# A change to a kernel

A Trainium2 kernel in Tile. Each change is traced through the code before it is run; then its result is given, and at the end why.

## The inputs

From the reference program:

~~~python
D_MODEL = 1024
BATCH = 1
SEQ = 512
DEPTH = 2
GRID_W = 64
NA_HEADS = 8
NA_HEAD_DIM = 64
NA_WIDTH = NA_HEADS * NA_HEAD_DIM
NA_ROWS = 8
NA_COLS = 16
Q_BLOCK_COLS = 16
KEY_BAND_COLS = Q_BLOCK_COLS + NA_COLS
N_COL_BLOCKS = GRID_W // Q_BLOCK_COLS
F_GROUPS = 4
F_GROUP_DIM = 128
F_WIDTH = F_GROUPS * F_GROUP_DIM
IN_COLS = 3 * NA_WIDTH + F_WIDTH + 2 * D_MODEL
D_FF = 2816
RMS_EPS = 1e-6
kernel_name = "hybrid_na_fnet_macaron_encoder"
_drawn_inputs = setup_inputs
def setup_inputs(seed: int = 0) -> dict:
    key = jax.random.key(seed)
    ks = jax.random.split(key, 20)
    L, D, F = DEPTH, D_MODEL, D_FF
    def w(k, shape, fan_in, mult=1.0):
        return jax.random.normal(k, shape, jnp.float32) * (mult * fan_in ** -0.5)
    def gain(k, shape):
        return 1.0 + 0.05 * jax.random.normal(k, shape, jnp.float32)
    return {
        "x": jax.random.normal(ks[0], (BATCH, SEQ, D), jnp.float32),
        "ffn1_norm": gain(ks[1], (L, D)),
        "ffn1_w_in": w(ks[2], (L, D, 2 * F), D),
        "ffn1_w_out": w(ks[3], (L, F, D), F),
        "mix_norm": gain(ks[4], (L, D)),
        "mix_w_in": w(ks[5], (L, D, IN_COLS), D),
        "mix_gate_bias": 0.1 * jax.random.normal(ks[6], (L, 2, D), jnp.float32),
        "na_rpb": 0.5 * jax.random.normal(ks[7], (L, NA_HEADS, 2 * NA_ROWS - 1, 2 * NA_COLS - 1), jnp.float32),
        "na_w_out": w(ks[8], (L, NA_WIDTH, D), NA_WIDTH),
        "f_w_out": w(ks[9], (L, F_WIDTH, D), F_WIDTH),
        "mix_w_o": w(ks[10], (L, D, D), D),
        "ffn2_norm": gain(ks[11], (L, D)),
        "ffn2_w_in": w(ks[12], (L, D, 2 * F), D),
        "ffn2_w_out": w(ks[13], (L, F, D), F),
        "final_norm": gain(ks[14], (D,)),
    }
def setup_inputs(seed=0):
    import zlib
    import numpy as np
    out = dict(_drawn_inputs(seed))
    spreads = {}
    factors = {'mix_gate_bias': 2.792}
    for name, (base, spread) in spreads.items():
        noise = np.random.default_rng([zlib.crc32(name.encode()), seed]).standard_normal(out[name].shape)
        drawn = base * np.exp(spread * noise) if base else spread * noise
        out[name] = __import__('jax').numpy.asarray(drawn.astype(out[name].dtype))
    for name, factor in factors.items():
        out[name] = (out[name] * factor).astype(out[name].dtype)
    return out
~~~

## The kernel

This version passes the check below. Parts that the changes do not touch are left out, as marked.

~~~python
from contextlib import ExitStack, nullcontext
import numpy as np
import concourse.bass as bass
import concourse.tile as tile
from concourse import mybir
from concourse._compat import with_exitstack
F32 = mybir.dt.float32
F32R = mybir.dt.float32r
BF16 = mybir.dt.bfloat16
I32 = mybir.dt.int32
AF = mybir.ActivationFunctionType
ALU = mybir.AluOpType
AX = mybir.AxisListType
P = 128
D = 1024
T = 512
L = 2
DT = D // P
TB = T // P
FF = 2816
FT = FF // P
ROWS, GW, CB = 8, 64, 8
NH, DH = 8, 64
EPS = 1e-6
NEG = -1.0e30
WARM = 9
AHEAD = 2
ORDER = (1, 5, 2, 6, 7, 3, 4)
FETCH = 8
BAND = (0, 1, 3, 4)
NB = 5
CHUNK = (((0, 1, 10), (2, 3, 4, 5), (6, 7, 8, 9)), ((11, 12, 13), (14, 15, 16, 17), (18, 19, 20, 21)))
PLACE = {f: (h, c, i) for h in range(2) for c in range(3) for i, f in enumerate(CHUNK[h][c])}
def _granules():
    names, at = [], {}
    def put(*key):
        at[key] = len(names)
        names.append(key)
# ... lines 39 to 73 left out
GRAN, GRAN_AT = _granules()
# ... lines 75 to 77 left out
):
    nc = tc.nc
    V, S, G, PE = nc.vector, nc.scalar, nc.gpsimd, nc.tensor
    cp = ctx.enter_context(tc.tile_pool(name="cp", bufs=1))
    sp = ctx.enter_context(tc.tile_pool(name="sp", bufs=1))
    np_ = ctx.enter_context(tc.tile_pool(name="np", bufs=1))
    wp = ctx.enter_context(tc.tile_pool(name="wp", bufs=1))
    kp = ctx.enter_context(tc.tile_pool(name="kp", bufs=1))
    pp = ctx.enter_context(tc.tile_pool(name="pp", bufs=8, space=bass.MemoryType.PSUM))
    dp = ctx.enter_context(tc.tile_pool(name="dp", bufs=2, space=bass.MemoryType.DRAM))
    uid = [0]
    def nm(s):
        uid[0] += 1
        return f"{s}_{uid[0]}"
    def slot(dt=F32, s="k", shape=(4, 256)):
        return kp.tile([P, *shape], dt, tag="k", name=nm(s), bufs=23)
    def hilo(s):
        t = slot(F32R, s, (2, T))
        return t[:, 0, :], t[:, 1, :]
    def bank(s="ps"):
        return pp.tile([P, T], F32, tag="ps", name=nm(s))
    def pair(s="ps"):
        return [bank(s), bank(s)]
    x = cp.tile([P, TB, D], F32, tag="x", name="x")
    gn = cp.tile([P, 6 * DT], F32, tag="gn", name="gn")
    idents = cp.tile([P, 2, P], F32, tag="ident", name="ident")
    ident, mirror = idents[:, 0, :], idents[:, 1, :]
    ones = cp.tile([P, 1], F32, tag="ones", name="ones")
# ... lines 106 to 110 left out
    for _ in range(WARM):
        PE.matmul(pw, warm[:, 0:P], warm, start=True, stop=True)
    class Raw:
        def __init__(self, key, n=1024, plus=None):
            self.key, self.n, self.plus, self.t = key, n, plus, None
        def load(self, parts=1):
            if self.t is None:
                self.t = raw_pool[0](self.n)
                for c in range(0, self.n, self.n // parts):
                    cs = slice(c, c + self.n // parts)
                    nc.sync.dma_start(out=self.t[:, cs], in_=wst[GRAN_AT[self.key]][:, cs])
                if self.plus:
                    G.dma_start(out=self.t, in_=wst[GRAN_AT[self.plus]][:, 0 : self.n], accum_op=ALU.add)
    class Item:
        def __init__(self, raw, add=None, neg=False, stage=0, parts=1, pieces=1, then=None):
            self.raw, self.add, self.neg, self.stage, self.parts = raw, add, neg, stage, parts
            self.pieces, self.then = pieces, then
        def load(self):
            self.raw.load(self.pieces)
            if self.add:
                self.add.load()
        def summed(self):
            if self.add:
                V.tensor_tensor(self.raw.t, self.raw.t, self.add.t, ALU.add)
                self.add = None
        def prep(self, nxt):
            n = self.raw.n
            hi = wp.tile([P, 1024], F32R, tag="whi", name=nm("whi"), bufs=3)[:, 0:n]
            lo = wp.tile([P, 1024], F32R, tag="wlo", name=nm("wlo"), bufs=3)[:, 0:n]
            t = self.raw.t
            self.summed()
            if self.neg:
                S.activation(hi, t, AF.Copy, scale=-1.0)
                self.last = V.scalar_tensor_tensor(lo, t, -1.0, hi.bitcast(F32), ALU.mult, ALU.subtract)
            else:
                for c in range(0, n, n // self.parts):
                    cs = slice(c, c + n // self.parts)
                    S.activation(hi[:, cs], t[:, cs], AF.Copy)
                    if nxt:
                        nxt.summed()
                    self.last = V.tensor_tensor(lo[:, cs], t[:, cs], hi[:, cs].bitcast(F32), ALU.subtract)
            if self.then:
                G.dma_start(out=t, in_=wst[GRAN_AT[self.then]][:, 0:n], accum_op=ALU.add)
            self.out = (hi, lo)
    def stage_items():
        items, st = [], 0
        def add(*a, **k):
            items.append(Item(*a, stage=st, **k))
        def strassen(s, name, idx, sizes, order, dma=False, behind=None):
            def key(q, g):
                return (s, name(q), idx, g) if g < 2 else (s, "h" + q, idx, 0)
            r = {}
            for q, q2 in (("a", None), ("b", None), ("c", "a"), ("d", "c")):
                r[q] = [Raw(key(q, g), n, q2 and key(q2, g)) for g, n in enumerate(sizes)]
            d2 = [Raw(key("d", g), n) for g, n in enumerate(sizes)]
            for m in order:
                for g in range(len(sizes)):
                    a, b, c, d = [r[q][g] for q in "abcd"]
                    if m == 1:
                        add(a, neg=True)
                    elif m == 2:
                        add(b)
                    elif m == 3:
                        add(d, None if dma else b)
                    elif m == 4:
                        add(d2[g])
                    elif m == 5:
                        add(d)
                    elif m == 6:
                        add(d, a, then=b.key if dma else None)
                    else:
                        add(c)
                for key in (behind or {}).get(m, ()):
                    add(Raw(key))
        def out_sizes(c):
            return (1024, 512) if c == 0 else (1024, 1024)
        def ffn(s):
            first = not items
            if first:
                for g in range(4):
                    add(Raw((s, "cl", g)), parts=2 if g < 2 else 1, pieces=2 if g == 0 else 1)
            for j in range(NB):
                order = (1, 2, 5, 6, 7, 3, 4) if first and j == 0 else (1, 5, 6, 2, 7, 3, 4)
                strassen(s, lambda q: q, j, (1024,) * (2 if first or j else 3), order)
            for order in ((1,), (2,), (5, 6, 7, 3), (4,)):
                for c in range(3):
                    strassen(s, lambda q: "o" + q, c, out_sizes(c), order)
        for l in range(L):
            ffn((l, 1))
            st += 1
            s = (l, 0)
            two = (1024, 1024)
            qk = [(s, "qk", g) for g in range(8)]
            strassen(s, lambda q: "u" + q, 0, two, (1, 5, 6, 2, 7, 3, 4), behind={5: qk[0:1], 6: qk[1:2], 2: qk[2:3]})
            for key in qk[3:] + [(s, "f", g) for g in range(4)]:
                add(Raw(key))
            st += 1
            for g in range(2):
                add(Raw((s, "n", 0, g)))
            for i in range(2):
                strassen(s, lambda q: "g" + q, i, two, ORDER, True)
            for g in range(2):
                add(Raw((s, "n", 1, g)))
            strassen(s, lambda q: "w" + q, 0, two, ORDER, True)
            ffn((l, 2))
        return items
    class Stream:
        def __init__(self):
            self.items = stage_items()
            self.pos = self.loaded = self.prepped = 0
            self.stage = 0
        def fetch(self, to):
            n = len(self.items)
            while self.loaded < min(to, n) and self.items[self.loaded].stage <= self.stage:
                self.items[self.loaded].load()
                self.loaded += 1
        def prep(self, to):
            n = len(self.items)
            while self.prepped < min(to, n) and self.items[self.prepped].stage <= self.stage:
                self.fetch(self.prepped + FETCH)
                ahead = self.items[self.prepped + 1 : min(self.prepped + 2, self.loaded)]
                self.items[self.prepped].prep(ahead[0] if ahead else None)
                self.prepped += 1
        def enter(self, stage):
            self.stage = stage
            self.fetch(self.prepped + FETCH)
        def finish_stage(self):
            self.prep(len(self.items))
        def next(self, ahead=AHEAD):
            self.prep(self.pos + 1 + ahead)
            it = self.items[self.pos]
            self.pos += 1
            return it.out
    ws = Stream()
    raw_pool = [None]
    def mm3(ps, lh, ll, rh, rl, start, stop, again=False):
        PE.matmul(ps, lh, rh, start=start, stop=False, skip_group_check=again)
        PE.matmul(ps, lh, rl, start=False, stop=False, skip_group_check=again)
        PE.matmul(ps, ll, rh, start=False, stop=stop, skip_group_check=again)
    def split(hi, lo, src, scale=None):
        if scale is None:
            S.activation(hi, src, AF.Copy)
            V.tensor_tensor(lo, src, hi.bitcast(F32), ALU.subtract)
            return
        S.activation(hi, src, AF.Copy, scale=scale)
        V.scalar_tensor_tensor(lo, src, scale, hi.bitcast(F32), ALU.mult, ALU.subtract)
    def small(s, n=8):
        return sp.tile([P, 8], F32, tag=s, name=nm(s), bufs=2)[:, 0:n]
    def rsqrt(ms, n):
        r, t = small("r", n), small("rt", n)
        V.tensor_single_scalar(t.bitcast(I32), ms.bitcast(I32), 1, ALU.logical_shift_right)
        V.tensor_scalar(r.bitcast(I32), t.bitcast(I32), -1.0, float(0x5F3759DF), ALU.mult, ALU.add)
        for _ in range(3):
            V.tensor_tensor(t, r, r, ALU.mult)
            V.scalar_tensor_tensor(t, t, -0.5, ms, ALU.mult, ALU.mult)
            V.scalar_tensor_tensor(r, t, 1.5, r, ALU.add, ALU.mult)
        return r
    class Norm:
        def __init__(self, idx):
            self.idx = idx
            self.mix = idx % 3 == 1
            self.ssq = small("ssq")
            self.inv = {}
            self.raw = {}
            self.due = []
            self.h = [None, None]
            self.l = [None, None]
        def squares(self, i, j, bs=(0, 1)):
            for tb in [2 * j + b for b in bs]:
                junk = sp.tile([P, T], BF16, tag="junk", name=nm("junk"), bufs=2)
                k = 4 * i + tb
                S.activation(junk, x[:, tb, i * T : (i + 1) * T], AF.Square, accum_out=self.ssq[:, k : k + 1])
        def tiles(self, i):
            if self.h[i] is None:
                self.h[i] = np_.tile([P, 4, T], F32R, tag="xh", name=nm("xh"), bufs=2)
                self.l[i] = np_.tile([P, 4, T], F32R, tag="xl", name=nm("xl"), bufs=2)
        def given(self, i, k, src):
            self.tiles(i)
            g = self.gain(4 * i + k)
            split(self.h[i][:, k, :], self.l[i][:, k, :], src, g)
            for j in range(2):
                if (i, j) not in self.raw:
                    self.raw[i, j] = slot(F32, "xr")
                V.tensor_scalar(self.raw[i, j][:, k, :], src[:, j * 256 : (j + 1) * 256], g, None, ALU.mult)
        def later(self, *quads):
            self.due += quads
        def settle(self):
            while self.due:
                self.quad(*self.due.pop(0))
        def quad(self, i, j):
            self.tiles(i)
            js = slice(j * 256, (j + 1) * 256)
            hq, lq = self.h[i][:, :, js], self.l[i][:, :, js]
            raw = self.raw[i, j] = slot(F32, "xr")
            for k2 in range(2):
                tr = bank("tr").rearrange("p (a b) -> p a b", a=2)
                for k in range(2):
                    d = (4 * i + 2 * k2 + k) * P
                    for b in range(2):
                        PE.transpose(tr[:, k, b * P : (b + 1) * P], x[:, 2 * j + b, d : d + P], ident)
                for k in range(2):
                    kt = 2 * k2 + k
                    S.activation(raw[:, kt, :], tr[:, k, :], AF.Copy, scale=self.gain(4 * i + kt))
            split(hq, lq, raw)
        def gain(self, kt):
            c = self.idx * DT + kt
            return gn[:, c : c + 1]
        def terms(self, tb):
            e, f = small("e", 1), small("ef", 1)
            V.tensor_scalar(e, self.ssq[:, tb : tb + 1], 1.0 / D, EPS, ALU.mult, ALU.add)
            V.tensor_scalar(f, e, -0.5, None, ALU.mult)
            return e, f
        def inverse(self, tb, e, f):
            b = self.ssq[:, 4 + tb : 5 + tb]
            q, mh, r, t = small("sq", 1), small("mh", 1), small("inv", 1), small("rt", 1)
            self.inv[tb] = r
            S.activation(q, b, AF.Sqrt, scale=1.0 / D, bias=e)
            yield
            V.tensor_scalar(mh, b, -0.5 / D, f, ALU.mult, ALU.add)
            V.reciprocal(r, q)
            yield
            V.tensor_scalar(t, r, r, mh, ALU.mult, ALU.mult)
            V.tensor_scalar(r, t, 1.5, r, ALU.add, ALU.mult)
            yield
        def inverses(self, a):
            ms, q, r, t = small("ms", 2), small("sq", 2), small("r", 2), small("rt", 2)
            for b in range(2):
                self.inv[a + b] = r[:, b : b + 1]
            V.tensor_tensor(ms, self.ssq[:, a : a + 2], self.ssq[:, 4 + a : 6 + a], ALU.add)
            yield
            V.tensor_scalar(ms, ms, 1.0 / D, EPS, ALU.mult, ALU.add)
            S.activation(q, ms, AF.Sqrt)
            yield
            V.reciprocal(r, q)
            yield
            V.tensor_tensor(t, r, r, ALU.mult)
            yield
            V.scalar_tensor_tensor(t, t, -0.5, ms, ALU.mult, ALU.mult)
            yield
            V.scalar_tensor_tensor(r, t, 1.5, r, ALU.add, ALU.mult)
            yield
        def rstd(self):
            ms = small("ms", 4)
            with tc.high_priority():
                V.tensor_tensor(ms, self.ssq[:, 0:4], self.ssq[:, 4:8], ALU.add)
                V.tensor_scalar(ms, ms, 1.0 / D, EPS, ALU.mult, ALU.add)
                self.r = rsqrt(ms, 4)
            if self.mix:
                pc = bank()
                PE.matmul(pc[:, 0:2], mirror, self.r[:, 3:1:-1], start=True, stop=True)
                self.rflip = small("rflip", 2)
                V.tensor_copy(self.rflip, pc[:, 0:2])
                return
            self.rh, self.r2 = small("rh", 4), small("r2", 4)
            V.tensor_single_scalar(self.rh, self.r, 0.5, ALU.mult)
            V.tensor_tensor(self.r2, self.r, self.r, ALU.mult)
        def spread(self, R):
            row = dp.tile([T], F32, tag="row", name=nm("row"))
            dst = bass.AP(tensor=row.tensor, offset=row.offset, ap=[[1, P], [P, 4]])
            G.dma_start(out=dst, in_=self.r)
            src = bass.AP(tensor=row.tensor, offset=row.offset, ap=[[0, P], [1, T]])
            G.dma_start(out=R, in_=src)
    def late_low(parts, again=False):
        for ps, lh, ll, rh, _, start, _ in parts:
            PE.matmul(ps, lh, rh, start=start, stop=False, skip_group_check=again)
            PE.matmul(ps, ll, rh, start=False, stop=False, skip_group_check=again)
        for ps, lh, _, _, rl, _, stop in parts:
            PE.matmul(ps, lh, rl, start=False, stop=stop, skip_group_check=again)
    def product(ps, acts, kts, start, stop=True, again=False, hook=None, by_block=False, ahead=AHEAD):
        h, l, off = acts
        n = (len(kts) + 1) // 2
        def granule(i, w, b):
            res = []
            for k, kt in enumerate(kts[2 * i : 2 * i + 2]):
                c, z = slice(off + b * P, off + (b + 1) * P), slice(k * T, (k + 1) * T)
                res.append((
                    ps[b], h[:, kt, c], l[:, kt, c], w[0][:, z], w[1][:, z], start and i + k == 0,
                    stop and 2 * i + k == len(kts) - 1,
                ))
            return res
        if by_block:
            w = [ws.next() for _ in range(n)]
            for b in range(2):
                for i in range(n):
                    late_low(granule(i, w[i], b), again)
            return
        for i in range(n):
            w = ws.next(AHEAD if i < n - 1 else ahead)
            if i < n - 1:
                late_low(granule(i, w, 0) + granule(i, w, 1), again)
            else:
                late_low(granule(i, w, 0), again)
                late_low(granule(i, w, 1), again)
            if hook and i == 0:
                hook()
# ... lines 406 to 420 left out
    def combo(dst, in0, in1, op, s):
        V.tensor_tensor(dst, in0, in1, op)
        return parts(dst, s)
    def parts(src, s):
        h, l = slot(F32R, s + "h"), slot(F32R, s + "l")
        split(h, l, src)
        return h, l, 0
    K4 = list(range(4))
    def snap(ps):
        t = slot(F32, "sn", (2, T))
        for b in range(2):
            S.activation(t[:, b, :], ps[b], AF.Copy)
        return t
    def less(ps, t):
        for b in range(2):
            res = V.tensor_tensor(t[:, b, :], ps[b], t[:, b, :], ALU.subtract)
        return res
    def combos(norm, t4):
        norm.tiles(0)
        norm.tiles(1)
        raw, hx, lx = norm.raw, norm.h, norm.l
        acts = {1: (hx[0], lx[0], 0), 2: (hx[1], lx[1], 0), 3: (hx[1], lx[1], 256)}
        if t4:
            acts[4] = (*t4, 0)
        def combine(m):
            if m == 5:
                V.tensor_tensor(raw[0, 0], raw[0, 0], raw[0, 1], ALU.subtract)
                acts[5] = parts(raw[0, 0], "t1")
            elif m == 7:
                V.tensor_tensor(raw[0, 1], raw[0, 1], raw[1, 1], ALU.subtract)
                acts[7] = parts(raw[0, 1], "t3")
            elif m == 6:
                V.tensor_tensor(raw[0, 0], raw[1, 1], raw[0, 0], ALU.add)
                acts[6] = parts(raw[0, 0], "t2")
            else:
                V.tensor_tensor(raw[1, 0], raw[1, 0], raw[0, 0], ALU.subtract)
                if t4:
                    split(*t4, raw[1, 0])
                else:
                    acts[4] = parts(raw[1, 0], "t4")
        return acts, combine
    def stage_ffn(norm, nxt, late):
        hx, lx = norm.h, norm.l
        at = {}
        def at_tile(h, j, c):
            if (h, j, c) not in at:
                at[h, j, c] = slot(F32, "at")
            return at[h, j, c]
        def to_at(a, j, f0, n):
            for q in range(0, n, 2):
                tr = bank("tr").rearrange("p (a b) -> p a b", a=2)
                for k in range(2):
                    for b in range(2):
                        PE.transpose(tr[:, k, b * P : (b + 1) * P], a[:, b, (q + k) * P : (q + k + 1) * P], ident)
                places = [PLACE[f0 + q + k] for k in range(2)]
                h, c, i = places[0]
                if places[1] == (h, c, i + 1):
                    S.activation(at_tile(h, j, c)[:, i : i + 2, :], tr, AF.Copy)
                else:
                    for k, (h, c, i) in enumerate(places):
                        S.activation(at_tile(h, j, c)[:, i, :], tr[:, k, :], AF.Copy)
        raw = norm.raw
        first = norm.idx == 0
        t4 = (hx[0][:, :, 256:512], lx[0][:, :, 256:512])
        pcl = [pair("cl"), pair("cl")] if first else None
        def plain(kt, w, kk, js):
            wh, wl = w
            c = slice(kk * T, (kk + 1) * T)
            i, k = divmod(kt, 4)
            parts = []
            for j in js:
                for b in range(2):
                    t = slice((2 * j + b) * P, (2 * j + b + 1) * P)
                    parts.append((pcl[j][b], hx[i][:, k, t], lx[i][:, k, t], wh[:, c], wl[:, c], kt == 0, kt == DT - 1))
            late_low(parts)
        acts, combine = combos(norm, t4)
        if first:
            for g in range(2):
                w = ws.next()
                for kk in range(2):
                    plain(2 * g + kk, w, kk, (0, 1))
            w2 = [ws.next(), ws.next()]
            for js in ((1,), (0,)):
                for g in range(2):
                    for kk in range(2):
                        plain(4 + 2 * g + kk, w2[g], kk, js)
            with tc.manual_schedule(engines={mybir.EngineType.DVE, mybir.EngineType.Activation}):
                b11, b12, b21, b22 = raw[0, 0], raw[0, 1], raw[1, 0], raw[1, 1]
                V.tensor_tensor(b11, b11, b12, ALU.subtract)
                V.tensor_tensor(b12, b12, b22, ALU.subtract)
                acts[5] = parts(b11, "t1")
                norm.squares(0, 0)
                norm.squares(1, 0)
                V.tensor_tensor(b22, b22, b11, ALU.add)
                acts[7] = parts(b12, "t3")
                V.tensor_tensor(b21, b21, b22, ALU.subtract)
                acts[6] = parts(b22, "t2")
                ws.prep(ws.pos + 3)
# ... lines 519 to 522 left out
        def plain_out():
            for j in range(2):
                th = slot(F32, "th", (2, 256))
                for b in range(2):
                    c = 2 * j + b
                    S.activation(th[:, b, :], pcl[j][b][:, 0:256], AF.Tanh, scale=norm.rh[:, c : c + 1])
                for b in range(2):
                    c = 2 * j + b
                    g, u = pcl[j][b][:, 0:256], pcl[j][b][:, 256:512]
                    V.scalar_tensor_tensor(th[:, b, :], th[:, b, :], 1.0, g, ALU.add, ALU.mult)
                    V.scalar_tensor_tensor(th[:, b, :], u, norm.r2[:, c : c + 1], th[:, b, :], ALU.mult, ALU.mult)
                late_at.append((th, j, 0, 2))
        def settle_at():
            while late_at:
                to_at(*late_at.pop(0))
        def gate(g, j):
            th = slot(F32, "th", (2, T))
            for b in range(2):
                c = 2 * j + b
                S.activation(th[:, b, :], g[:, b, :], AF.Tanh, scale=norm.rh[:, c : c + 1])
            V.scalar_tensor_tensor(th, th, 1.0, g, ALU.add, ALU.mult)
            return th
        def times(z, u, j):
            for b in range(2):
                c = 2 * j + b
                V.scalar_tensor_tensor(z[:, b, :], u[b], norm.r2[:, c : c + 1], z[:, b, :], ALU.mult, ALU.mult)
        def part(h, j, c):
            return at[h, j, c][:, 0 : len(CHUNK[0][c]), :]
        def hl(src, c, s):
            n = len(CHUNK[0][c])
            h, l = slot(F32R, s + "h"), slot(F32R, s + "l")
            split(h[:, 0:n, :], l[:, 0:n, :], src)
            return h, l, 0
        def comb(dst, in0, in1, op):
            V.tensor_tensor(dst, in0, in1, op)
            return dst
        def update(ps, i, j, sign, bs=(0, 1)):
            for b in bs:
                v = x[:, 2 * j + b, i * T : (i + 1) * T]
                V.scalar_tensor_tensor(v, ps[b], 0.25 * sign, v, ALU.mult, ALU.add)
# ... lines 563 to 575 left out
        def make(i):
            if i < len(steps) and i not in made:
                m, c, f = steps[i]
                made[i] = hl(f(), c, f"c{m}")
        def two(settle):
            pa = pair("A")
            product(pa, acts[1], K4, True)
            s1 = snap(pa)
            if settle:
                settle_at()
            pb = pair("B")
            product(pb, acts[5], K4, True)
            return pa, pb, s1, snap(pb)
        def second(s1):
            pc = pair("C")
            product(pc, acts[2], K4, True)
            less(pc, s1)
        def half_gate(g, j):
            r = R[:, j * 256 : (j + 1) * 256].unsqueeze(1).to_broadcast([P, 2, 256])
            th = slot(F32, "th", (2, 256))
            V.tensor_tensor(g, g, r, ALU.mult)
            S.activation(th, g, AF.Tanh, scale=0.5)
            V.scalar_tensor_tensor(g, th, 1.0, g, ALU.add, ALU.mult)
            return r
        def half_times(g, r, u, to, j):
            V.tensor_tensor(to, u, r, ALU.mult)
            V.tensor_tensor(at_tile(0, j, 0)[:, 0:2, :], g, to, ALU.mult)
        def first_block():
            f0 = 2
            def snap_T(ps):
                t = slot(F32, "sn", (2, 256))
                S.activation(t, ps.rearrange("p (m t) -> p m t", m=2), AF.Copy)
                return t
            def less_T(ps, t):
                V.tensor_tensor(t, ps.rearrange("p (m t) -> p m t", m=2), t, ALU.subtract)
# ... lines 611 to 658 left out
        if not first:
            R = slot(F32, "R", (2, T))[:, 0, :]
# ... lines 661 to 701 left out
        ps = {}
        for i, (m, c, _) in enumerate(steps):
# ... lines 704 to 791 left out
    def half(tb, i=None):
        c = slice(0, D) if i is None else slice(i * T, (i + 1) * T)
        return ob[tb][:, c], x[:, tb, c], gf[0][:, c], out[:, tb, c]
    def gained(tb, i):
        if tb not in ob:
            ob[tb] = slot(F32, "o", (D,))
        o_, v, g, _ = half(tb, i)
        V.tensor_tensor(o_, v, g, ALU.mult)
    def scaled(norm, tb):
        o_, _, _, to = half(tb)
        S.activation(o_, o_, AF.Copy, scale=norm.inv[tb])
        nc.sync.dma_start(out=to, in_=o_)
    def whole(norm, tb, i):
        if tb not in ob:
            ob[tb] = slot(F32, "o", (D,))
        o_, v, g, to = half(tb, i)
        V.scalar_tensor_tensor(o_, v, norm.inv[tb], g, ALU.mult, ALU.mult)
        nc.sync.dma_start(out=to, in_=o_)
    def stage_mixer(l, norm, nxt):
        mp = mix_pool[0]
        mir = mp.tile([P, P], F32R, tag="mir", name=nm("mir"), bufs=1)
        def tmp(dt=F32, s="x"):
            return mp.tile([P, T], dt, tag="tmp", name=nm(s), bufs=8)
        ch = mp.tile([P, 2, 2, P], F32R, tag="ch", name=nm("ch"), bufs=1)
        R = mp.tile([P, T], F32, tag="R", name=nm("R"), bufs=1)
# ... lines 817 to 819 left out
        dfs, rots = [], []
        def constants():
            for _ in range(2):
                dfs.append(hilo("dft"))
            rt = slot(F32, "rot", (2, T))
            for hl in range(2):
                for c in range(2):
                    tc.keep_in_program_order(G.dma_start(out=dfs[c][hl], in_=dft[hl, c]))
                src = bass.AP(tensor=rot.tensor, offset=rot.offset + hl * T, ap=[[0, P], [1, T]])
                rots.append(rt[:, hl, :])
                tc.keep_in_program_order(G.dma_start(out=rots[hl], in_=src))
        def proj_T(scale):
            ps = bank()
            wh, wl = ws.next()
            for kt in range(DT):
                c = slice(kt * P, (kt + 1) * P)
                mm3(ps, wh[:, c], wl[:, c], *xs[kt], kt == 0, kt == DT - 1)
            def out():
                t = tmp(s="q")
                V.tensor_tensor(t, ps, R, ALU.mult)
                hi, lo = hilo("q")
                split(hi, lo, t, scale)
                return hi, lo
            return out
        def proj_UV():
            acts, combine = combos(norm, None)
            pa = pair("A")
            product(pa, acts[1], K4, True)
            combine(5)
            s1 = snap(pa)
            pb = pair("B")
            product(pb, acts[5], K4, True)
            norm.settle()
            norm.rstd()
            norm.spread(R)
            combine(6)
            sb = snap(pb)
            q0 = proj_T(DH**-0.5)
            product(pa, acts[6], K4, False, again=True)
            s2 = snap(pa)
            combine(7)
            k0 = proj_T(None)
            pc = pair("C")
            product(pc, acts[2], K4, True)
            with tc.issue_after(less(pc, s1).ins):
                q[0] = q0()
            q1 = proj_T(DH**-0.5)
            combine(4)
            with tc.issue_after(ws.items[ws.prepped - 1].last.ins):
                k[0] = k0()
            product(pa, acts[7], K4, False, again=True)
            less(pa, sb)
            q[1] = q1()
            constants()
            product(pb, acts[3], K4, False, again=True)
            less(pb, s2)
            uh, ul = slot(F32R, "uh", (2, T)), slot(F32R, "ul", (2, T))
            split(uh, ul, s2)
            vt = [None] * 4
            def v_out(c, src):
                t = vt[c] = slot(F32R, "v", (2, T))
                split(t[:, 0, :], t[:, 1, :], src, norm.r[:, c : c + 1])
            for b in range(2):
                v_out(2 + b, sb[:, b, :])
            product(pa, acts[4], K4, False, again=True)
            us = []
            S.activation(mir, mirror, AF.Copy)
            for c in range(2):
                pm = bank()
                PE.matmul(pm, mir, uh[:, 1 - c, :], start=True, stop=False)
                PE.matmul(pm, mir, ul[:, 1 - c, :], start=False, stop=True)
                t = tmp(s="uf")
                S.activation(t, pm, AF.Copy, scale=norm.rflip[:, c : c + 1])
                both = []
                for op in (ALU.add, ALU.subtract):
                    w = tmp(s="ue")
                    V.scalar_tensor_tensor(w, s1[:, c, :], norm.r[:, c : c + 1], t, ALU.mult, op)
                    hi, lo = hilo("u")
                    split(hi, lo, w)
                    both.append((hi, lo))
                us.append(both)
            for b in range(2):
                v_out(b, pa[b])
            return us, vt
# ... lines 904 to 921 left out
        def four_ch(g):
            bh, bl = bt[g]
            p1, p2 = bank(), bank()
            mm3(p1[:, 0:258], ch[:, 0, 0, :], ch[:, 0, 1, :], bh[:, 0:258], bl[:, 0:258], True, True)
            mm3(p2[:, 0:256], ch[:, 1, 0, :], ch[:, 1, 1, :], bh[:, 256:512], bl[:, 256:512], True, True)
            qs = tmp(s="fq")
            V.memset(qs[:, 0:1], 0.0)
            S.activation(qs[:, 1:256], p2[:, 1:256], AF.Copy)
            y = tmp(s="fy")
            V.tensor_tensor(y[:, 0:256], p1[:, 0:256], qs[:, 0:256], ALU.subtract)
            V.tensor_copy(y[:, 256:257], p1[:, 256:257])
            V.tensor_tensor(y[:, 511:256:-1], p1[:, 1:256], qs[:, 1:256], ALU.add)
            hi, lo = hilo("y")
            yv = y.rearrange("p (r b c) -> p b r c", r=8, b=8)
            hv = hi.rearrange("p (b r c) -> p b r c", b=8, r=8)
            S.activation(hv, yv, AF.Copy)
            V.tensor_tensor(lo.rearrange("p (b r c) -> p b r c", b=8, r=8), yv, hv.bitcast(F32), ALU.subtract)
            yf.append((hi, lo))
        o, q, k, bms = [], {}, {}, {}
        def proj_q(hp):
            q[hp] = proj_T(DH**-0.5)()
        def proj_k(hp):
            k[hp] = proj_T(None)()
        def bias_for(hp):
            bms[hp] = []
            for e in range(2):
                res = mp.tile([P, 3, 256], F32, tag="bm", name=nm("bm"), bufs=4)
                nc.sync.dma_start(out=res, in_=bias_in[(l * NH + 2 * hp + e)])
                bms[hp].append(res)
        def att_scores(i):
            hp, pr = divmod(i, 2)
            (qh, ql), (kh, kl) = q[hp], k[hp]
            ps = [bank(), bank()]
            for jj in range(2):
                j = 2 * pr + jj
                ks = slice(BAND[j] * 64, BAND[j] * 64 + 256)
                qs = slice(j * P, (j + 1) * P)
                for i, (a, b) in enumerate(((qh, kh), (qh, kl), (ql, kh))):
                    for e in range(2):
                        r = slice(64 * e, 64 * e + 64)
                        PE.matmul(
                            ps[e][:, jj * 256 : (jj + 1) * 256], a[r, qs], b[r, ks], start=i == 0, stop=i == 2
                        )
            return ps
        def att_probs(i, ps):
            hp, pr = divmod(i, 2)
            s_ = [tmp(s="s"), tmp(s="s")]
            nmx = sp.tile([P, 4], F32, tag="nmx", name=nm("nmx"), bufs=4)
            sm = sp.tile([P, 4], F32, tag="sm", name=nm("sm"), bufs=4)
            rs = sp.tile([P, 4], F32, tag="rs", name=nm("rs"), bufs=4)
# ... lines 972 to 1019 left out
        sc, pt_ = {}, {}
        def att_outs(hp):
            o.append(hilo("o"))
            for i in (2 * hp, 2 * hp + 1):
                att_out(i, pt_.pop(i))
        def att_next(hp):
            if hp:
                for i in (2 * hp - 2, 2 * hp - 1):
                    pt_[i] = att_trans(sc.pop(i))
            if hp < 4:
                ps = [att_scores(i) for i in (2 * hp, 2 * hp + 1)]
                for i, p in zip((2 * hp, 2 * hp + 1), ps):
                    sc[i] = att_probs(i, p)
        def rows_of(src, tb, w):
            ps = bank()
            t = slice(tb * P, (tb + 1) * P)
            for kt, (h_, l_) in enumerate(src):
                wh, wl = w[kt // 2]
                c = slice((kt % 2) * T, (kt % 2 + 1) * T)
                mm3(ps, h_[:, t], l_[:, t], wh[:, c], wl[:, c], kt == 0, kt == 3)
            return ps
        fs, ns = {}, {}
        def fill(src, to, i, w=None):
            w = w or [ws.next(), ws.next()]
            for tb in range(TB):
                if tb % 2 == 0:
                    to[i, tb // 2] = slot(F32, "fs", (2, T))
                ps = rows_of(src, tb, w)
                S.activation(to[i, tb // 2][:, tb % 2, :], ps, AF.Copy)
                yield
        def gate_block(i, bias, acts, after):
            r = norm.r
            def arg(src, which, j):
                t = src if src is not None else slot(F32, "ga", (2, T))
                for b in range(2):
                    c = 2 * j + b
                    V.scalar_tensor_tensor(
                        t[:, b, :], pa[b] if src is None else t[:, b, :], r[:, c : c + 1],
                        bias[which][:, i * T : (i + 1) * T], ALU.mult, ALU.add,
                    )
                S.activation(t, t, AF.Tanh, scale=0.5)
                return t
            def gated(t, y):
                V.scalar_tensor_tensor(y, t, 1.0, y, ALU.add, ALU.mult)
            done = []
            def both(j):
                if j in done and (i, j) in ns:
                    V.tensor_tensor(fs[i, j], fs[i, j], ns[i, j], ALU.add)
                done.append(j)
            def with_f(t, j):
                gated(t, fs[i, j])
                both(j)
            def with_n(t, j):
                if (i, j) in ns:
                    gated(t, ns[i, j])
                    both(j)
                else:
                    ga[j] = t
# ... lines 1078 to 1110 left out
        def merge(i, ga, w, j):
            for b in range(2):
                ps = rows_of(o, 2 * j + b, w)
                g = ga[j][:, b, :]
                V.scalar_tensor_tensor(g, g, 1.0, ps, ALU.add, ALU.mult)
            V.tensor_tensor(ga[j], ga[j], fs[i, j], ALU.add)
        mq = {}
        def to_channels(i, ga, j):
            mq[i, j] = slot(F32, "mq")
            for q in range(2):
                tr = bank("tr").rearrange("p (a b) -> p a b", a=2)
                for k in range(2):
                    for b in range(2):
                        d = (2 * q + k) * P
                        PE.transpose(tr[:, k, b * P : (b + 1) * P], ga[j][:, b, d : d + P], ident)
                S.activation(mq[i, j][:, 2 * q : 2 * q + 2, :], tr, AF.Copy)
# ... lines 1127 to 1135 left out
        def f_rows():
            for i in range(2):
                yield from fill(yf, fs, i)
        f_fill = f_rows()
        def f_some(n):
            for _ in range(n):
                next(f_fill)
# ... lines 1143 to 1162 left out
        B = {(i, j): [z[i].bitcast(F32)[:, :, j * 256 : (j + 1) * 256] for z in (hx, lx)] for i in range(2) for j in range(2)}
        def minus(p, q, s):
            t = [slot(F32, s), slot(F32, s)]
            for z in range(2):
                V.tensor_tensor(t[z], p[z], q[z], ALU.subtract)
                yield t
            V.tensor_tensor(t[0], t[0], t[1], ALU.add)
            yield t
# ... lines 1171 to 1181 left out
        t12, _ = next(first)
# ... lines 1183 to 1189 left out
        acts = {1: (hx[0], lx[0], 0), 2: (hx[1], lx[1], 0), 3: (hx[1], lx[1], 256), 4: (hx[0], lx[0], 256)}
        def high(src, s):
            h = slot(F32R, s + "h")
            S.activation(h, src, AF.Copy)
            return h
        def low(h, src, s):
            l_ = slot(F32R, s + "l")
            V.tensor_tensor(l_, src, h.bitcast(F32), ALU.subtract)
            return h, l_, 0
        with tc.manual_schedule(engines={mybir.EngineType.DVE, mybir.EngineType.Activation}):
# ... lines 1200 to 1210 left out
        for _ in fill(o, ns, 0, w):
            pass
        def behind_weights():
            return tc.issue_after(ws.items[ws.prepped - 1].last.ins)
        def third_parts():
            with behind_weights():
                t3, _ = next(third)
                h3 = high(t3, "t3")
                acts[7] = low(h3, t3, "t3")
        def fourth():
            with behind_weights():
                V.tensor_tensor(t12, B[1, 0][0], t12, ALU.subtract)
                V.tensor_tensor(t12, t12, B[1, 0][1], ALU.add)
                split(hx[0][:, :, 256:512], lx[0][:, :, 256:512], t12)
# ... lines 1225 to 1232 left out
        pa = pair("wA")
        product(pa, a1, K4, True, hook=lambda: to_channels(1, ga1, 1))
# ... lines 1235 to 1240 left out
        pb = pair("wB")
# ... lines 1242 to 1246 left out
        pc = pair("wC")
        product(pc, a2, K4, True)
        with tc.manual_schedule(engines={mybir.EngineType.PE}):
# ... lines 1250 to 1263 left out
        product(pa, a4, K4, False, again=True, hook=lambda: nxt.quad(0, 1))
# ... lines 1265 to 1267 left out
    def put(ps, i, j, sign, bs=(0, 1)):
        for b in bs:
            v = x[:, 2 * j + b, i * T : (i + 1) * T]
            V.scalar_tensor_tensor(v, ps[b], 0.5 * sign, v, ALU.mult, ALU.add)
    scope = [None]
    mix_pool = [None]
    def ffn_raw(n):
        return scope_pool[0].tile([P, 1024], F32, tag="raw", name=nm("raw"), bufs=9)[:, 0:n]
    def mix_raw(n):
        return slot(F32, "raw", (1024,))
    scope_pool = [None]
    def swap_pools(kind, fetch=True):
# ... lines 1280 to 1283 left out
        scope_pool[0] = scope[0].enter_context(tc.tile_pool(name=name, bufs=1, reuse_waits="tile"))
# ... lines 1285 to 1291 left out
    S.dma_start(out=gn, in_=gains)
    swap_pools(0, False)
    norm = Norm(0)
    with tc.manual_schedule(engines={mybir.EngineType.SP}):
# ... lines 1296 to 1309 left out
        norm, nxt = nxt, Norm(3 * l + 2)
        stage_mixer(l, norm, nxt)
        norm, nxt = nxt, Norm(3 * l + 3)
        stage_ffn(norm, nxt, l == L - 1)
        norm = nxt
    scope[0].close()
def _units(w):
    k, m = w.shape
    return w.reshape(k // P, P, m // P, P).transpose(2, 0, 1, 3)
def _qk_granules(w_in):
    a = _units(w_in[:, 0:1024]).reshape(2, 4, DT, P, P).transpose(1, 0, 2, 3, 4).reshape(8, DT, P, P)
    return a.transpose(0, 2, 1, 3).reshape(8, P, DT * P)
def _wide(w, kts, c0):
    return np.concatenate([w[k * P : (k + 1) * P, c0 : c0 + T] for k in kts], axis=1)
# ... lines 1324 to 1352 left out
        _, v, u, ga, gf = np.split(wi, [1024, 1536, 2048, 3072], axis=1)
        for i, z in enumerate(_qk_granules(wi)):
            wst[GRAN_AT[s, "qk", i]] = z
        def four(name, i, w1, c1, w2, c2):
            for z in range(2):
                k1, k2 = (2 * z, 2 * z + 1), (4 + 2 * z, 5 + 2 * z)
                for q, m, c, k in (("a", w1, c1, k1), ("b", w1, c1, k2), ("c", w2, c2, k1), ("d", w2, c2, k2)):
                    wst[GRAN_AT[s, name + q, i, z]] = _wide(m, k, c)
# ... lines 1361 to 1369 left out
def _round12(a):
    b = np.ascontiguousarray(a, np.float32).view(np.uint32).astype(np.uint64)
    b = (b + 0x7FF + ((b >> 12) & 1)) & ~np.uint64(0xFFF)
    return b.astype(np.uint32).view(np.float32)
# ... lines 1374 to 1386 left out
def _constants():
# ... lines 1388 to 1395 left out
    rot = np.stack([np.tile(np.cos(phi), 2), np.tile(np.sin(phi), 2)]).astype(np.float32)
    full = cols.astype(np.float32)
    hi = _round12(full)
# ... lines 1399 to 1404 left out
def kernel(**inputs):
# ... lines 1406 to 1424 left out
    args = [nc.dram_tensor(k, v.shape, F32, kind="ExternalInput").ap() for k, v in arrays.items()]
    o = nc.dram_tensor("out_0_dram", (P, TB, D), F32, kind="ExternalOutput").ap()
# ... lines 1427 to 1433 left out
~~~

## The check

Each version is built for the chip and then run in the instruction-level simulator with its race detector on. The run must end, and the outputs must be finite and agree with the reference within bounds. A version can fail by a data race, a semaphore race, a deadlock, NaN or inf, wrong values, a read of memory that it has not written, or a refusal by the build. The simulator fills memory that was never written with NaN and refuses most reads of bytes that still belong to an earlier tile. Tile gives a tile its slot at its first write; tiles of one tag take their slots in the order in which the code first writes them, while other ready work may be reordered; a deadlock over slots is found when the kernel is built. The race detector takes semaphore waits and drains, with what follows from them, as order. Queue order serves between TensorE's matmuls and transposes, except in the row-tile case below; on another engine it does not order a compute instruction's write after an earlier compute instruction's read, whatever the distance. It also counts as data races, when nothing orders them, two engines on one PSUM bank and 32-partition quadrant, reads included; two matmuls from different row tiles of one tiling mode into one bank and quadrant; and two Pool instructions in which different Q7 cores both read or both write the same 16 partitions, the cores being counted from each operand's start partition. A wait on an engine's compute instruction covers its earlier compute instructions. Most reads of SBUF or PSUM bytes last written under another tensor's name are refused, padding included.

## Change 1, to the kernel above

~~~diff
--- before.py
+++ after.py
@@ -201,7 +201,7 @@
             s = (l, 0)
             two = (1024, 1024)
             qk = [(s, "qk", g) for g in range(8)]
-            strassen(s, lambda q: "u" + q, 0, two, (1, 5, 6, 2, 7, 3, 4), behind={5: qk[0:1], 6: qk[1:2], 2: qk[2:3]})
+            strassen(s, lambda q: "u" + q, 0, two, (1, 5, 6, 2, 7, 3, 4), True, behind={5: qk[0:1], 6: qk[1:2], 2: qk[2:3]})
             for key in qk[3:] + [(s, "f", g) for g in range(4)]:
                 add(Raw(key))
             st += 1
@@ -219,6 +219,7 @@
             self.items = stage_items()
             self.pos = self.loaded = self.prepped = 0
             self.stage = 0
+            self.depth = FETCH
         def fetch(self, to):
             n = len(self.items)
             while self.loaded < min(to, n) and self.items[self.loaded].stage <= self.stage:
@@ -227,13 +228,13 @@
         def prep(self, to):
             n = len(self.items)
             while self.prepped < min(to, n) and self.items[self.prepped].stage <= self.stage:
-                self.fetch(self.prepped + FETCH)
+                self.fetch(self.prepped + self.depth)
                 ahead = self.items[self.prepped + 1 : min(self.prepped + 2, self.loaded)]
                 self.items[self.prepped].prep(ahead[0] if ahead else None)
                 self.prepped += 1
         def enter(self, stage):
             self.stage = stage
-            self.fetch(self.prepped + FETCH)
+            self.fetch(self.prepped + self.depth)
         def finish_stage(self):
             self.prep(len(self.items))
         def next(self, ahead=AHEAD):
@@ -298,6 +299,8 @@
             while self.due:
                 self.quad(*self.due.pop(0))
         def quad(self, i, j):
+            self.quad_high(i, j)()
+        def quad_high(self, i, j):
             self.tiles(i)
             js = slice(j * 256, (j + 1) * 256)
             hq, lq = self.h[i][:, :, js], self.l[i][:, :, js]
@@ -311,7 +314,8 @@
                 for k in range(2):
                     kt = 2 * k2 + k
                     S.activation(raw[:, kt, :], tr[:, k, :], AF.Copy, scale=self.gain(4 * i + kt))
-            split(hq, lq, raw)
+            S.activation(hq, raw, AF.Copy)
+            return lambda: V.tensor_tensor(lq, raw, hq.bitcast(F32), ALU.subtract)
         def gain(self, kt):
             c = self.idx * DT + kt
             return gn[:, c : c + 1]
@@ -356,14 +360,15 @@
                 V.tensor_scalar(ms, ms, 1.0 / D, EPS, ALU.mult, ALU.add)
                 self.r = rsqrt(ms, 4)
             if self.mix:
-                pc = bank()
-                PE.matmul(pc[:, 0:2], mirror, self.r[:, 3:1:-1], start=True, stop=True)
-                self.rflip = small("rflip", 2)
-                V.tensor_copy(self.rflip, pc[:, 0:2])
                 return
             self.rh, self.r2 = small("rh", 4), small("r2", 4)
             V.tensor_single_scalar(self.rh, self.r, 0.5, ALU.mult)
             V.tensor_tensor(self.r2, self.r, self.r, ALU.mult)
+        def flip(self):
+            pc = bank()
+            PE.matmul(pc[:, 0:2], mirror, self.r[:, 3:1:-1], start=True, stop=True)
+            self.rflip = small("rflip", 2)
+            V.tensor_copy(self.rflip, pc[:, 0:2])
         def spread(self, R):
             row = dp.tile([T], F32, tag="row", name=nm("row"))
             dst = bass.AP(tensor=row.tensor, offset=row.offset, ap=[[1, P], [P, 4]])
@@ -443,21 +448,20 @@
         if t4:
             acts[4] = (*t4, 0)
         def combine(m):
-            if m == 5:
-                V.tensor_tensor(raw[0, 0], raw[0, 0], raw[0, 1], ALU.subtract)
-                acts[5] = parts(raw[0, 0], "t1")
-            elif m == 7:
-                V.tensor_tensor(raw[0, 1], raw[0, 1], raw[1, 1], ALU.subtract)
-                acts[7] = parts(raw[0, 1], "t3")
-            elif m == 6:
-                V.tensor_tensor(raw[0, 0], raw[1, 1], raw[0, 0], ALU.add)
-                acts[6] = parts(raw[0, 0], "t2")
-            else:
-                V.tensor_tensor(raw[1, 0], raw[1, 0], raw[0, 0], ALU.subtract)
-                if t4:
-                    split(*t4, raw[1, 0])
-                else:
-                    acts[4] = parts(raw[1, 0], "t4")
+            p, a, b, op = {
+                5: ((0, 0), (0, 0), (0, 1), ALU.subtract),
+                7: ((0, 1), (0, 1), (1, 1), ALU.subtract),
+                6: ((0, 0), (1, 1), (0, 0), ALU.add),
+                4: ((1, 0), (1, 0), (0, 0), ALU.subtract),
+            }[m]
+            V.tensor_tensor(raw[p], raw[a], raw[b], op)
+            if m != 4 or not t4:
+                acts[m] = (slot(F32R, f"t{m}h"), slot(F32R, f"t{m}l"), 0)
+            h, l, _ = acts[m]
+            S.activation(h, raw[p], AF.Copy)
+            yield
+            V.tensor_tensor(l, raw[p], h.bitcast(F32), ALU.subtract)
+            yield
         return acts, combine
     def stage_ffn(norm, nxt, late):
         hx, lx = norm.h, norm.l
@@ -493,7 +497,10 @@
                     t = slice((2 * j + b) * P, (2 * j + b + 1) * P)
                     parts.append((pcl[j][b], hx[i][:, k, t], lx[i][:, k, t], wh[:, c], wl[:, c], kt == 0, kt == DT - 1))
             late_low(parts)
-        acts, combine = combos(norm, t4)
+        acts, steps_of = combos(norm, t4)
+        def combine(m):
+            for _ in steps_of(m):
+                pass
         if first:
             for g in range(2):
                 w = ws.next()
@@ -838,40 +845,66 @@
                 t = tmp(s="q")
                 V.tensor_tensor(t, ps, R, ALU.mult)
                 hi, lo = hilo("q")
-                split(hi, lo, t, scale)
-                return hi, lo
+                if scale is None:
+                    S.activation(hi, t, AF.Copy)
+                else:
+                    S.activation(hi, t, AF.Copy, scale=scale)
+                def rest():
+                    if scale is None:
+                        V.tensor_tensor(lo, t, hi.bitcast(F32), ALU.subtract)
+                    else:
+                        V.scalar_tensor_tensor(lo, t, scale, hi.bitcast(F32), ALU.mult, ALU.subtract)
+                    return hi, lo
+                return rest
             return out
         def proj_UV():
             acts, combine = combos(norm, None)
-            pa = pair("A")
-            product(pa, acts[1], K4, True)
-            combine(5)
-            s1 = snap(pa)
-            pb = pair("B")
-            product(pb, acts[5], K4, True)
-            norm.settle()
-            norm.rstd()
-            norm.spread(R)
-            combine(6)
-            sb = snap(pb)
-            q0 = proj_T(DH**-0.5)
-            product(pa, acts[6], K4, False, again=True)
-            s2 = snap(pa)
-            combine(7)
-            k0 = proj_T(None)
-            pc = pair("C")
-            product(pc, acts[2], K4, True)
-            with tc.issue_after(less(pc, s1).ins):
+            ws.depth = 8
+            with tc.manual_schedule(engines={mybir.EngineType.DVE, mybir.EngineType.Activation}):
+                t = {5: combine(5)}
+                def step(m):
+                    if m not in t:
+                        t[m] = combine(m)
+                    next(t[m])
+                def t1():
+                    step(5)
+                    step(5)
+                pa = pair("A")
+                product(pa, acts[1], K4, True, hook=t1)
+                norm.rstd()
+                norm.spread(R)
+                ws.prep(ws.pos + 3)
+                low10 = norm.quad_high(*norm.due.pop(0))
+                s1 = snap(pa)
+                step(6)
+                pb = pair("B")
+                product(pb, acts[5], K4, True, hook=low10)
+                sb = snap(pb)
+                step(6)
+                q0 = proj_T(DH**-0.5)
+                step(7)
+                step(7)
+                product(pa, acts[6], K4, False, again=True)
+                s2 = snap(pa)
+                k0 = proj_T(None)
+                step(4)
+                q0 = q0()
+                step(4)
+                pc = pair("C")
+                product(pc, acts[2], K4, True)
                 q[0] = q0()
-            q1 = proj_T(DH**-0.5)
-            combine(4)
-            with tc.issue_after(ws.items[ws.prepped - 1].last.ins):
+                q1 = proj_T(DH**-0.5)
+                k0 = k0()
+                less(pc, s1)
                 k[0] = k0()
-            product(pa, acts[7], K4, False, again=True)
-            less(pa, sb)
-            q[1] = q1()
-            constants()
-            product(pb, acts[3], K4, False, again=True)
+                norm.flip()
+                product(pa, acts[7], K4, False, again=True)
+                q1 = q1()
+                constants()
+                less(pa, sb)
+                q[1] = q1()
+                product(pb, acts[3], K4, False, again=True)
+            ws.depth = FETCH
             less(pb, s2)
             uh, ul = slot(F32R, "uh", (2, T)), slot(F32R, "ul", (2, T))
             split(uh, ul, s2)
@@ -939,9 +972,9 @@
             yf.append((hi, lo))
         o, q, k, bms = [], {}, {}, {}
         def proj_q(hp):
-            q[hp] = proj_T(DH**-0.5)()
+            q[hp] = proj_T(DH**-0.5)()()
         def proj_k(hp):
-            k[hp] = proj_T(None)()
+            k[hp] = proj_T(None)()()
         def bias_for(hp):
             bms[hp] = []
             for e in range(2):
~~~

### Trace

1. The hunks, in order.
 - `strassen(... "u" ..., True, behind=...)`: the u weights take the `dma` branch at m=6 and m=3.
 - `self.depth = FETCH`, `prep`, `enter`: the fetch distance becomes a field. `proj_UV` sets it to 8, then back to `FETCH`.
 - `quad_high`: ScalarE writes `hq`, and the VectorE write of `lq` is returned as a lambda.
 - `rstd` loses the mirror matmul. `flip` holds it, with one "ps" bank and the "rflip" tag.
 - `combos.combine` becomes a generator with two yields. `stage_ffn` drains it.
 - `proj_T` now returns in three stages.
 - `proj_UV` is reordered under `manual_schedule` for DVE and Activation, touching "k" slots, "tmp", PSUM pairs and `R`.
 - `proj_q` and `proj_k` use `()()`.

2. Do the u weights keep their values? The fifth positional argument is `order`, the sixth is `dma`, and `behind` is by keyword, so the call binds. `Raw` d is loaded as D plus the accumulated C. m=5 uses that. m=6 has `add=a`, giving D+C+A. Before, m=3 added the raw tile b on VectorE; now `then=b.key` issues `G.dma_start(out=t, ..., accum_op=ALU.add)` after m=6's `hi` and `lo` have read `t`. m=3 is then `add(d, None)` on D+C+A+B. The row `wst[GRAN_AT[b.key]]` holds what b was loaded from, and b is never changed in place. Sizes are 1024 on both sides. The accumulate is fp32 on the Pool queue, where the Trainium skill's DMA page puts accumulation. That page also warns that an accumulate beside another access of its bytes loses data. Here the tile framework sees the reads of `t`, the accumulate and m=3's read as accesses of one tile and puts waits between them. The values stand.

3. Can `nxt.summed()` touch a tile at the wrong time? Items of the u stage by index: 0 a0, 1 a1, 2 d0, 3 d1, 4 qk0, 5 and 6 m6, 7 qk1, 8 b0, 9 b1, 10 qk2, 11 c0, 12 c1, 13 and 14 m3, 15 and 16 d2, 17 qk3 onward. Preparing item 4 sums item 5 (d0+=a0) after items 2 and 3 were prepared. Preparing item 5 sums item 6, on d1, while the accumulate goes to d0. Item 13 has no add. This closes.

4. Does consumption match the new body? acts1 takes 0,1; acts5 takes 2,3; q0 takes 4; acts6 takes 5,6; k0 takes 7; acts2 takes 8,9; q1 takes 10; acts7 takes 11,12; acts3 takes 13,14; acts4 takes 15,16. This is the list's order. The extra `ws.prep(ws.pos + 3)` has pos=2 and prepares item 4 early. Its "whi" slot (3 buffers) is item 1's, whose matmuls were written in product acts1, already emitted. No engine waits there on something later in its own order.

5. Does the generator keep the arithmetic? Calls run 5, 6, 7, 4. For 5: raw00 = raw00 - raw01. For 6: raw00 = raw11 + raw00. For 7: raw01 = raw01 - raw11. For 4: raw10 = raw10 - raw00. The old order was the same. `step` advances each generator twice: 5 in the hook; 6 before and after product acts5; 7 twice before product acts6; 4 around `q0 = q0()`. Each low part is thus written before its product. `acts[5]` is looked up after hook `t1` filled it, since `product` runs hooks at i=0. In `stage_ffn`, `acts[4]` is preset to `(*t4, 0)`, and `m != 4 or not t4` keeps it, so the two writes equal `split(*t4, ...)`.

6. Is the late quad complete? `settle()` drained all of `due`; the new code pops one. The `later` calls are not printed, so the count is not visible. `low10` names (1,0), consistent with `step(6)` needing raw11 and only `step(4)` needing raw10. `quad_high` fills raw10 and `hx[1]`'s high part. `hook=low10` fills the low part during product acts5, ahead of acts2. Nothing printed contradicts a single entry.

7. `rstd` now precedes that quad. Does it read an unwritten sum? `quad` writes no `ssq`; `squares` does, and no `squares` call stood between the old and new places. `spread(R)` writes `R` before `q0()` reads it. `flip` reads `norm.r`, and `rflip` is read afterwards, by the `us` loop.

8. PSUM banks, eight. pa takes 2. The two tr banks are evacuated by ScalarE before `snap(pa)`. pb brings 4, q0 5, k0 6. `q0 = q0()` reads q0's bank before pc is written: 5+2=7. q1 makes 8. Then `k0()` frees one and `less(pc, s1)` two, before `flip` takes one. The fixed VectorE order puts those releases before `flip`'s copy. At `flip`, pa, pb and q1 are 5, plus 1. No cycle.

9. "k" slots, 23. `swap_pools` is partly unseen, so take the worse case, in which stream raws live in "k". After next(0) there are 8 raws, three xr, and t1h and t1l: 13. qk2 makes 14, c0 15. qk0 and a0 go: 13. xr10, s1 and t2h make 16; c1 makes 17 before a1 goes; sb 17. t1 goes, t2l comes: 16. t3h and t3l make 18, then raw01 and raw11 go. Around acts2, with t4, q0, s1, s2, sb, d2 and qk3, the count is about 15 to 17. k0, q1 and the three slots of `constants` bring about 18, f0 and f1 pass through at 19, and uh, ul and v reach about 22 while s2 and sb go. The two b raws leave earlier than before. The fixed order has no starved slot.

10. The three-stage `proj_T`: does any caller keep the function instead of the pair? q0 and k0 are called twice, with rebinding, then stored; q1 the same. `proj_q` and `proj_k` have one more call. Between `hi` and `rest`, `t` stays live in "tmp": at most three of 8. The branch on `scale` repeats `split`.

11. Accumulation across snapshots: `snap(pa)` precedes acts6 into pa; `s2` precedes acts7; `less(pa, sb)` comes before acts4; `sb = snap(pb)` precedes acts3. No matmul of another group targets those banks, so the has_written bits persist as the Trainium skill's PSUM page describes. Same-bank accesses of two engines are serialized by the framework.

12. `rstd` opens `tc.high_priority()` inside `manual_schedule`. Its VectorE operations depend only on `ssq`, written earlier, so either order is satisfiable. Whether the builder allows that nesting is not shown. Removing the two `issue_after` blocks drops ordering hints only; data waits are separate.

13. Weighing: no fault was found. The riskiest new access is the Pool accumulate of b onto `t` between m=6 and m=3, closed by `G.dma_start(out=t, ..., accum_op=ALU.add)` standing after the `hi`/`lo` reads on a tracked tile. What remains is the unseen count in `due` and the fixed order against slots. The forecast is a pass.

Verdict before the run: it passes the check (chance of passing: 80 in 100).

### Result

The version passed the check.

## Why change 1 passed

A near version deadlocked:

~~~text
DeadlockException: Deadlock detected!
Tile bm_760_3891 (needed by I-3892, InstDMACopy from kernel.py::982) is waiting for a slot of tag 'bm' of pool 'stage_526' (bufs=4); all of that tag's slots are held by bm_657_3410, bm_658_3412, bm_706_3649, bm_707_3651.
Tile ps_609_3219 (needed by I-3220, InstMatmult from kernel.py::369) is waiting for a slot of tag 'ps' of pool 'pp' (bufs=8); all of that tag's slots are held by A_552_2910, A_553_2911, B_572_2996, B_573_2997, C_598_3151, C_599_3152, ps_591_3113, ps_605_3188.
If the tiles on a line above must be live at the same time, raise bufs= for their tag or give some of them another tag.
  line 1460, in kernel: with tile.TileContext(nc) as tc:
~~~

From that version to this one:

~~~diff
--- before.py
+++ after.py
@@ -860,5 +860,5 @@
         def proj_UV():
             acts, combine = combos(norm, None)
-            ws.depth = 5
+            ws.depth = 8
             with tc.manual_schedule(engines={mybir.EngineType.DVE, mybir.EngineType.Activation}):
                 t = {5: combine(5)}
@@ -895,8 +895,8 @@
                 q[0] = q0()
                 q1 = proj_T(DH**-0.5)
-                norm.flip()
                 k0 = k0()
                 less(pc, s1)
                 k[0] = k0()
+                norm.flip()
                 product(pa, acts[7], K4, False, again=True)
                 q1 = q1()
~~~

The change could most easily have broken on the eight "ps" banks in `proj_UV`. Once `q1 = proj_T(DH**-0.5)` is traced, pa, pb and pc hold six banks, and k0 and q1 hold the other two. `norm.flip()` needs a ninth.

The block is under `tc.manual_schedule` for DVE and Activation, so VectorE keeps the written order. Here `k0 = k0()` reads k0's bank and `less(pc, s1)` reads the C pair before `flip` is written. Three banks come free, and `flip`'s bank is the sixth in use.

The near version wrote `norm.flip()` before both reads. `V.tensor_copy(self.rflip, pc[:, 0:2])` then stood ahead of them on VectorE. It waited for a matmul that had no bank, while the reads that free banks waited behind it. The message lists this state: `ps_609_3219` waits, and the holders are the A, B and C pairs, `ps_591_3113` (likely k0) and `ps_605_3188` (likely q1).

The `bm` line is likely a consequence, since later attention work never frees its tiles. `ws.depth` moves only weight prefetch and takes no "ps" bank. A run with only one of the two edits is not run. The rule comes from the message and the written-order scheduling in the code.

On a chip. No chip run of this version is shown, and a pass in the simulator leaves that open.

The trace in hindsight. Step 8 decided it. Its counts recount correctly: 7 with pc, 8 with q1, then 5 plus 1 at `flip`, with the releases named before `flip`'s copy. The near version's message confirms the full eight. Step 6 rested on the unseen `later` calls, step 9 on the partly unseen `swap_pools` and on "about" counts, and step 12 on a guess about `tc.high_priority()` nested in `manual_schedule`. The pass settles these for this build: the nesting is accepted, one popped quad gives right values, and the "k" slots suffice.

To carry over. When a block is put under a fixed VectorE order and a PSUM user is moved in it, count the live banks at that point and check that the reads that free a bank are written before the engine's first instruction that depends on the new one.
